# A change to a kernel

A Trainium2 kernel in Tile for eight cores. Each change is traced through the code before it is run; then its result is given, and at the end why.

## The inputs

From the reference program:

~~~python
D_MODEL = 1024
BATCH = 1
SEQ = 1024
DEPTH = 1
MIX_WIDTH = D_MODEL
POOL_WIDTH = MIX_WIDTH // 2
POOL_WINDOWS = (2, 4, 8, 16)
N_POOL_GROUPS = len(POOL_WINDOWS)
POOL_GROUP = POOL_WIDTH // N_POOL_GROUPS
NA_WIDTH = MIX_WIDTH - POOL_WIDTH
NA_HEAD_DIM = 64
NA_HEADS = NA_WIDTH // NA_HEAD_DIM
GRID_W = 64
WIN_ROWS = 8
WIN_COLS = 16
COL_BLOCK = 16
COL_BAND = 2 * WIN_COLS
N_COL_BLOCKS = GRID_W // COL_BLOCK
D_FF = 4 * D_MODEL
IN_WIDTH = POOL_WIDTH + 3 * NA_WIDTH
EPS = 1e-6
kernel_name = "hybrid_pool_neighbourhood_attn_block"
_drawn_inputs = setup_float32
def setup_float32(seed: int = 0) -> dict:
    key = jax.random.key(0)
    ks = jax.random.split(key, 12)
    f32 = jnp.float32
    x = jax.random.normal(ks[0], (BATCH, SEQ, D_MODEL), f32)
    norm_mix_g = 1.0 + 0.02 * jax.random.normal(ks[1], (DEPTH, D_MODEL), f32)
    w_in = jax.random.normal(ks[2], (DEPTH, D_MODEL, IN_WIDTH), f32) * D_MODEL ** -0.5
    w_pool = jax.random.normal(ks[3], (DEPTH, N_POOL_GROUPS, POOL_GROUP, POOL_GROUP), f32) * POOL_GROUP ** -0.5
    pool_scale = 1.0 + 0.1 * jax.random.normal(ks[4], (DEPTH, POOL_WIDTH), f32)
    rpb = 0.5 * jax.random.normal(ks[5], (DEPTH, NA_HEADS, 2 * WIN_ROWS - 1, 2 * WIN_COLS - 1), f32)
    w_out = jax.random.normal(ks[6], (DEPTH, MIX_WIDTH, D_MODEL), f32) * MIX_WIDTH ** -0.5
    norm_mlp_g = 1.0 + 0.02 * jax.random.normal(ks[7], (DEPTH, D_MODEL), f32)
    w_up = jax.random.normal(ks[8], (DEPTH, D_MODEL, D_FF), f32) * D_MODEL ** -0.5
    w_down = jax.random.normal(ks[9], (DEPTH, D_FF, D_MODEL), f32) * D_FF ** -0.5
    final_g = 1.0 + 0.02 * jax.random.normal(ks[10], (D_MODEL,), f32)
    return {"x": x, "norm_mix_g": norm_mix_g, "w_in": w_in, "w_pool": w_pool,
            "pool_scale": pool_scale, "rpb": rpb, "w_out": w_out,
            "norm_mlp_g": norm_mlp_g, "w_up": w_up, "w_down": w_down,
            "final_g": final_g}
def setup_float32(seed=0):
    import zlib
    import numpy as np
    out = dict(_drawn_inputs(seed))
    spreads = {}
    factors = {'norm_mix_g': 4.407, 'norm_mlp_g': 3.445, 'final_g': 2.916}
    for name, (base, spread) in spreads.items():
        noise = np.random.default_rng([zlib.crc32(name.encode()), seed]).standard_normal(out[name].shape)
        drawn = base * np.exp(spread * noise) if base else spread * noise
        out[name] = __import__('jax').numpy.asarray(drawn.astype(out[name].dtype))
    for name, factor in factors.items():
        out[name] = (out[name] * factor).astype(out[name].dtype)
    return out
def setup_inputs():
    return {k: jnp.asarray(v).astype(jnp.bfloat16) for k, v in setup_float32(0).items()}
~~~

## The kernel

This version passes the check below.

~~~python
import numpy as np
import ml_dtypes
import concourse.bass as bass
from concourse import mybir
ALL = ("core_a", "core_b", "hbm")
WINDOWS = (2, 4, 8, 16)
NEG = -1e30
EPS = 1e-6
def input_shard_spec():
    return {"x": (None, ALL, None), "rpb": (None, ALL, None, None)}
def pool_tables():
    T = 1024
    t = np.arange(T)
    tab = np.zeros((4, 128, 5, 128), np.float32)
    for g, w in enumerate(WINDOWS):
        lo = np.clip(t - w // 2, 0, T)
        hi = np.clip(t - w // 2 + w, 0, T)
        s = np.arange(T)[:, None]
        B = ((s >= lo[None]) & (s < hi[None])) / (hi - lo)[None].astype(np.float32)
        B = B - np.eye(T, dtype=np.float32)
        tab[g, :, 0] = B[0:128, 0:128]
        tab[g, :, 1] = B[128:256, 128:256]
        tab[g, :, 2] = B[896:1024, 896:1024]
        tab[g, :, 3] = B[128:256, 256:384]
        tab[g, :, 4] = B[256:384, 128:256]
    return tab.reshape(512, 640).astype(ml_dtypes.bfloat16)
def const_table():
    c = np.zeros((128, 128 + 128 + 64), np.float32)
    c[:, 0:128] = np.eye(128)
    for dc in range(31):
        c[dc, 128 + 78 - dc] = 1.0
    cols = np.arange(64)
    c0 = np.clip(cols - 8, 0, 48)
    ok = (cols[None] >= c0[:, None]) & (cols[None] < c0[:, None] + 16)
    m = np.where(ok, 0.0, NEG)
    c[0:64, 256:320] = m
    c[64:128, 256:320] = m
    return c.astype(ml_dtypes.bfloat16)
def kernel(tc, ins, outs):
    nc = tc.nc
    f32, bf = mybir.dt.float32, mybir.dt.bfloat16
    AF, OP, AX = mybir.ActivationFunctionType, mybir.AluOpType, mybir.AxisListType
    GROUPS = [list(range(8))]
    PE, ACT, DVE, POOL, SP = nc.tensor, nc.scalar, nc.vector, nc.gpsimd, nc.sync
    def after(a, b):
        tc.add_manual_dep(
            a.ins, b.ins.name,
            mybir.DependencyInfo(mybir.DependencyClass.Sync, mybir.DependencyReason.DATA),
            reason="order")
    ctab = nc.inline_tensor(const_table(), name="ctab")
    ptab = nc.inline_tensor(pool_tables(), name="ptab")
    pid = SP.partition_id()
    with tc.sbuf_pool(name="sb", bufs=1) as sb, tc.sbuf_pool(name="wk", bufs=2) as wk:
        x_sb = sb.tile([128, 1024], bf, name="x_sb")
        SP.dma_start(out=x_sb[:], in_=ins["x"][0])
        cst = sb.tile([128, 320], bf, name="cst")
        ACT.dma_start(out=cst[:], in_=ctab[:, :])
        ident = cst[:, 0:128]
        rp = sb.tile([15, 31], bf, name="rp")
        ACT.dma_start(out=rp[:], in_=ins["rpb"][0, 0])
        gv = sb.tile([20, 128], bf, name="gv")
        POOL.dma_start(out=gv[0:8, :], in_=ins["norm_mix_g"][0].rearrange("(a p) -> a p", p=128))
        POOL.dma_start(out=gv[8:16, :], in_=ins["norm_mlp_g"][0].rearrange("(a p) -> a p", p=128))
        POOL.dma_start(out=gv[16:20, :], in_=ins["pool_scale"][0].rearrange("(a p) -> a p", p=128))
        win = ins["w_in"][0].rearrange("(a p) f -> p a f", p=128)
        wqv = sb.tile([128, 2, 8, 128], bf, name="wqv", tag="w4")
        wqk, wvu = wqv[:, 0], wqv[:, 1]
        SP.dma_start(out=wqk[:, :, 0:64], in_=win[:, :, bass.ds(pid * 64 + 512, 64)])
        SP.dma_start(out=wqk[:, :, 64:128], in_=win[:, :, bass.ds(pid * 64 + 1024, 64)])
        SP.dma_start(out=wvu[:, :, 0:64], in_=win[:, :, bass.ds(pid * 64 + 1536, 64)])
        SP.dma_start(out=wvu[:, :, 64:128], in_=win[:, :, bass.ds(pid * 64, 64)])
        B = sb.tile([128, 5, 128], bf, name="B")
        SP.dma_start(out=B[:], in_=ptab[bass.ds((pid // 2) * 128, 128), :].rearrange("p (s t) -> p s t", s=5))
        wpool = sb.tile([64, 8, 128], bf, name="wpool")
        POOL.dma_start(out=wpool[:], in_=ins["w_pool"][0].rearrange("g (h c) d -> c (g h) d", h=2))
        gfin = sb.tile([128, 1024], bf, name="gfin")
        POOL.dma_start(out=gfin[:], in_=ins["final_g"][:].partition_broadcast(128))
        epst = sb.tile([128, 1], f32, name="epst")
        ss = sb.tile([128, 1], f32, name="ss")
        rstd = sb.tile([128, 1], f32, name="rstd")
        h = sb.tile([128, 1024], bf, name="h")
        ACT.activation(h[:], x_sb[:], AF.Square, scale=1.0 / 32, accum_out=ss[:])
        POOL.memset(epst[:], -0.5)
        DVE.tensor_scalar(ss[:], ss[:], EPS, None, OP.add)
        POOL.tensor_tensor(rstd[:], ss[:], epst[:], OP.pow)
        DVE.tensor_scalar(h[:], x_sb[:], rstd[:], None, OP.mult)
        g = sb.tile([128, 20], f32, name="g")
        hT = [sb.tile([128, 4, 128], bf, name=f"hT{i}") for i in range(2)]
        hAt = sb.tile([128, 2, 8, 4, 128], bf, name="hAt", tag="A")
        hA = [hAt[:, i] for i in range(2)]
        T2 = sb.tile([128, 16, 64], bf, name="T2")
        TI = sb.tile([128, 9, 64], bf, name="TI")
        rpT = sb.tile([31, 15], bf, name="rpT")
        qkT = sb.tile([64, 2, 1024], bf, name="qkT", tag="q4")
        qT, kT = qkT[:, 0], qkT[:, 1]
        vt = sb.tile([128, 8, 64], bf, name="vt")
        ut = sb.tile([128, 8, 64], bf, name="ut")
        with tc.psum_pool(name="p1", bufs=1) as pp:
            bps = pp.tile([128, 64, 16], f32, name="bps")
            tps = [pp.tile([128, 4, 128], bf, name=f"tps{i}") for i in range(2)]
            gps = pp.tile([128, 4, 128], bf, name="gps", tag="tps1")
            gp = pp.tile([128, 20], bf, name="gp", tag="tps0")
            PE.transpose(gp[:], gv[:], ident[0:20, 0:20])
            DVE.tensor_copy(g[:], gp[:])
            rps = pp.tile([31, 15], bf, name="rps", tag="tps1")
            PE.transpose(rps[:], rp[:], ident[0:15, 0:15])
            DVE.tensor_copy(rpT[:], rps[:])
            for k in range(64):
                sel = cst[0:31, 128 + 63 - k:128 + 127 - k]
                PE.matmul(bps[0:64, k, 0:15], sel, rpT[:], start=True, stop=True)
                PE.matmul(bps[64:128, k, 1:16], sel, rpT[:], start=True, stop=True)
            DVE.memset(T2[0:64, 15, :], NEG)
            DVE.memset(T2[64:128, 0, :], NEG)
            mask = cst[:, 256:320]
            DVE.tensor_tensor(T2[0:64, 0:15, :], bps[0:64, :, 0:15].rearrange("p k d -> p d k"),
                              mask[0:64].unsqueeze(1).to_broadcast([64, 15, 64]), OP.add)
            DVE.tensor_tensor(T2[64:128, 1:16, :], bps[64:128, :, 1:16].rearrange("p k d -> p d k"),
                              mask[64:128].unsqueeze(1).to_broadcast([64, 15, 64]), OP.add)
            POOL.tensor_copy(TI[:], T2[:, 3:12, :])
            POOL.memset(TI[0:64, 8, :], NEG)
            POOL.memset(TI[64:128, 0, :], NEG)
            POOL.tensor_tensor(wqk, wqk, g[:, 0:8].unsqueeze(2).to_broadcast([128, 8, 128]), OP.mult)
            POOL.tensor_tensor(wvu, wvu, g[:, 0:8].unsqueeze(2).to_broadcast([128, 8, 128]), OP.mult)
            hps = [pp.tile([128, 4, 128], bf, name=f"hps{i}", tag=f"tps{i}") for i in range(2)]
            ev = []
            for i in range(2):
                for a in range(4):
                    PE.transpose(hps[i][:, a, :], h[:, (4 * i + a) * 128:(4 * i + a + 1) * 128], ident)
            DVE.tensor_copy(hT[0][:], hps[0][:])
            last_ev = ACT.copy(hT[1][:], hps[1][:])
            with tc.collective(replica_groups=GROUPS, shared_outs=[hA[0], hA[1]], sems=2) as cc:
                for i in range(2):
                    inc = cc.remote_dma_broadcast_einops(hA[i], hT[i][:], remote_sem=cc.sems[i],
                                                         repeat="R p a t -> S p R a t")
                for i in range(2):
                    cc.wait_inc(cc.sems[i], inc, acquire=[hA[i]])
            qk = pp.tile([128, 2, 512], f32, name="qk")
            vu = pp.tile([128, 8, 128], f32, name="vu")
            for k in range(8):
                i, a = k // 4, k % 4
                for n in range(2):
                    PE.matmul(qk[:, n, :], wqk[:, k, :], hA[i][:, 4 * n:4 * n + 4, a, :], start=(k == 0), stop=(k == 7))
                for j in range(8):
                    PE.matmul(vu[:, j, :], hA[i][:, j, a, :], wvu[:, k, :], start=(k == 0 and j % 4 == 0), stop=(k == 7), skip_group_check=True)
            DVE.tensor_scalar(qT, qk[0:64].rearrange("p n t -> p (n t)"), 0.125, None, OP.mult)
            ACT.copy(kT, qk[64:128].rearrange("p n t -> p (n t)"))
            DVE.tensor_copy(vt[:], vu[:, :, 0:64])
            ACT.copy(ut[:], vu[:, :, 64:128])
        wout = sb.tile([128, 8, 1024], bf, name="wout")
        wo = ins["w_out"][0].rearrange("(a p) f -> p a f", p=128)
        d0 = SP.dma_start(out=wout[:, 0:4], in_=wo[:, 0:4])
        after(d0, last_ev)
        SP.dma_start(out=wout[:, 4:8], in_=wo[:, 4:8])
        wup4 = [sb.tile([128, 2, 8, 512], bf, name=f"wup{i}") for i in range(4)]
        wup = [wup4[i // 2][:, i % 2] for i in range(8)]
        wu = ins["w_up"][0].rearrange("(a p) f -> p a f", p=128)
        for i in range(8):
            for hh in range(2):
                SP.dma_start(out=wup[i][:, :, 256 * hh:256 * hh + 256], in_=wu[:, :, 512 * i + 256 * hh:512 * i + 256 * hh + 256])
        wdn = [sb.tile([128, 4, 1024], bf, name=f"wdn{i}") for i in range(8)]
        wd = ins["w_down"][0].rearrange("(a p) f -> p a f", p=128)
        for i in range(8):
            for hh in range(2):
                SP.dma_start(out=wdn[i][:, 2 * hh:2 * hh + 2], in_=wd[:, 4 * i + 2 * hh:4 * i + 2 * hh + 2])
        OT = sb.tile([64, 8, 128], bf, name="OT")
        Z = sb.tile([128, 9, 128], bf, name="Z")
        pT = sb.tile([64, 8, 128], bf, name="pT")
        Zp = sb.tile([64, 8, 128], bf, name="Zp")
        mixT = sb.tile([128, 4, 128], bf, name="mixT")
        x2 = sb.tile([128, 1024], f32, name="x2", tag="w4")
        x2b = sb.tile([128, 1024], bf, name="x2b", tag="h")
        with tc.psum_pool(name="p2", bufs=1, reuse_waits="tile") as pp:
            for half in range(2):
                pl = pp.tile([64, 4, 128], f32, name="pl", tag="misc", bufs=2)
                for jj in range(4):
                    j = 4 * half + jj
                    mid = 0 if j == 0 else (2 if j == 7 else 1)
                    PE.matmul(pl[:, jj, :], ut[:, j, :], B[:, mid, :], start=True, stop=False, skip_group_check=True)
                    if j > 0:
                        PE.matmul(pl[:, jj, :], ut[:, j - 1, :], B[:, 3, :], start=False, stop=(j == 7), skip_group_check=True)
                    if j < 7:
                        PE.matmul(pl[:, jj, :], ut[:, j + 1, :], B[:, 4, :], start=False, stop=True, skip_group_check=True)
                DVE.tensor_copy(pT[:, 4 * half:4 * half + 4, :], pl[:])
            with tc.collective(replica_groups=GROUPS, shared_outs=[Zp[:]], sems=1) as cc:
                inc = cc.remote_dma_broadcast_einops(Zp[:], pT[:], remote_sem=cc.sems[0], rearrange="R p S t -> S p R t")
                cc.wait_inc(cc.sems[0], inc, acquire=[Zp[:]])
            for j in range(8):
                r = 2 * j
                inter = 4 <= r <= 11
                k0 = min(max(r - 4, 0), 8) * 64
                nk = 576 if inter else 512
                S = pp.tile([128, 1024], f32, name="S", tag="S", bufs=2)
                PE.matmul(S[:, 0:512], qT[:, 128 * j:128 * j + 128], kT[:, k0:k0 + 512], start=True, stop=True)
                if inter:
                    PE.matmul(S[:, 512:576], qT[:, 128 * j:128 * j + 128], kT[:, k0 + 512:k0 + 576], start=True, stop=True)
                if inter:
                    bias = TI[:].rearrange("p a b -> p (a b)")
                else:
                    o = k0 // 64 - r + 7
                    bias = T2[:, o:o + 8, :].rearrange("p a b -> p (a b)")
                Sb = wk.tile([128, 576], f32, name="Sb")
                DVE.tensor_tensor(Sb[:, 0:nk], S[:, 0:nk], bias, OP.add)
                nmax = wk.tile([128, 1], f32, name="nmax")
                DVE.tensor_reduce(nmax[:], Sb[:, 0:nk], AX.X, OP.max, negate=True)
                P = wk.tile([128, 576], bf, name="P")
                sm = wk.tile([128, 1], f32, name="sm")
                ACT.activation(P[:, 0:nk], Sb[:, 0:nk], AF.Exp, bias=nmax[:], accum_out=sm[:])
                rec = wk.tile([128, 1], f32, name="rec")
                DVE.reciprocal(rec[:], sm[:])
                pt = pp.tile([128, 5, 128], bf, name="pt", tag="pt", bufs=2)
                for c in range(4):
                    PE.transpose(pt[:, c, :], P[:, 128 * c:128 * c + 128], ident)
                if inter:
                    PE.transpose(pt[0:64, 4, :], P[:, 512:576], ident)
                PT = wk.tile([128, 5, 128], bf, name="PT")
                ACT.copy(PT[:, 0:4], pt[:, 0:4])
                if inter:
                    DVE.tensor_copy(PT[0:64, 4], pt[0:64, 4])
                O = pp.tile([128, 64], f32, name="O", tag="misc", bufs=2)
                v0 = k0 // 128
                for c in range(4):
                    PE.matmul(O[:], PT[:, c, :], vt[:, v0 + c, :], start=(c == 0), stop=(c == 3 and not inter))
                if inter:
                    PE.matmul(O[:], PT[0:64, 4, :], vt[0:64, v0 + 4, :], start=False, stop=True)
                Ob = wk.tile([128, 64], bf, name="Ob")
                DVE.tensor_scalar(Ob[:], O[:], rec[:], None, OP.mult)
                ot = pp.tile([64, 128], bf, name="ot", tag="misc", bufs=2)
                PE.transpose(ot[:], Ob[:], ident)
                DVE.tensor_copy(OT[:, j, :], ot[:])
            with tc.collective(replica_groups=GROUPS, shared_outs=[Z[0:64, 1:9], Z[64:128, 0:8]], sems=1) as cc:
                inc = cc.remote_dma_broadcast_einops(Z[0:64, 1:9], OT[:], remote_sem=cc.sems[0], rearrange="R p S t -> S p R t")
                inc += cc.remote_dma_broadcast_einops(Z[64:128, 0:8], OT[:], remote_sem=cc.sems[0], rearrange="R p S t -> S p R t")
                cc.wait_inc(cc.sems[0], inc, acquire=[Z[0:64, 1:9], Z[64:128, 0:8]])
        with tc.psum_pool(name="p3", bufs=1, reuse_waits="tile") as pp:
            mx = pp.tile([128, 4, 128], f32, name="mx")
            for gi in range(4):
                for hh in range(2):
                    PE.matmul(mx[:, gi, :], wpool[:, 2 * gi + hh, :], Zp[:, 2 * gi + hh, :], start=(hh == 0), stop=(hh == 1), skip_group_check=True)
            DVE.tensor_tensor(mixT[:], mx[:], g[:, 16:20].unsqueeze(2).to_broadcast([128, 4, 128]), OP.mult)
            xp = pp.tile([128, 2, 512], f32, name="xp")
            for n in range(2):
                for gi in range(4):
                    PE.matmul(xp[:, n, :], mixT[:, gi, :], wout[:, gi, 512 * n:512 * n + 512], start=(gi == 0), stop=False)
            for n in range(2):
                for i in range(4):
                    PE.matmul(xp[:, n, :], Z[:, 2 * i + 1, :], wout[:, 4 + i, 512 * n:512 * n + 512], start=False, stop=(i == 3))
            for n in range(2):
                DVE.tensor_tensor(x2b[:, 512 * n:512 * n + 512], xp[:, n, :], x_sb[:, 512 * n:512 * n + 512], OP.add)
            for n in range(2):
                DVE.tensor_tensor(x2[:, 512 * n:512 * n + 512], xp[:, n, :], x_sb[:, 512 * n:512 * n + 512], OP.add)
            h2T = sb.tile([128, 8, 128], bf, name="h2T", tag="pT")
            junk = sb.tile([128, 1024], bf, name="junk", tag="wpool")
            for n in range(2):
                tp = pp.tile([128, 4, 128], bf, name="tp", bufs=2)
                for a in range(4):
                    PE.transpose(tp[:, a, :], x2b[:, 512 * n + 128 * a:512 * n + 128 * a + 128], ident)
                DVE.tensor_tensor(h2T[:, 4 * n:4 * n + 4, :], tp[:], g[:, 8 + 4 * n:12 + 4 * n].unsqueeze(2).to_broadcast([128, 4, 128]), OP.mult)
            ss2 = sb.tile([128, 1], f32, name="ss2")
            r2 = sb.tile([128, 1], f32, name="r2")
            ACT.activation(junk[:], x2[:], AF.Square, scale=1.0 / 32, accum_out=ss2[:])
            DVE.tensor_scalar(ss2[:], ss2[:], EPS, None, OP.add)
            DVE.reciprocal(r2[:], ss2[:])
            hid = sb.tile([128, 32, 128], bf, name="hid", tag="A")
            for i in range(8):
                up = pp.tile([128, 4, 128], f32, name="up", bufs=2)
                for f in range(4):
                    for k in range(8):
                        PE.matmul(up[:, f, :], wup[i][:, k, 128 * f:128 * f + 128], h2T[:, k, :], start=(k == 0), stop=(k == 7), skip_group_check=True)
                hs = hid[:, 4 * i:4 * i + 4, :].rearrange("p a t -> p (a t)")
                uv = up[:].rearrange("p a t -> p (a t)")
                rl = wk.tile([128, 512], bf, name="rl")
                ACT.activation(rl[:], uv, AF.Relu)
                DVE.scalar_tensor_tensor(hs, uv, 0.0, rl[:], OP.max, OP.mult)
            yp = pp.tile([128, 2, 512], f32, name="yp", tag="xp")
            for f in range(32):
                for n in range(2):
                    PE.matmul(yp[:, n, :], hid[:, f, :], wdn[f // 4][:, f % 4, 512 * n:512 * n + 512], start=(f == 0), stop=(f == 31))
            x3 = sb.tile([128, 1024], f32, name="x3", tag="q4")
            ss3 = sb.tile([128, 2], f32, name="ss3")
            for n in range(2):
                sl = slice(512 * n, 512 * n + 512)
                DVE.scalar_tensor_tensor(x3[:, sl], yp[:, n, :], r2[:], x2[:, sl], OP.mult, OP.add)
                ACT.activation(junk[:, sl], x3[:, sl], AF.Square, scale=1.0 / 32, accum_out=ss3[:, n:n + 1])
            s3 = sb.tile([128, 1], f32, name="s3")
            DVE.tensor_tensor(s3[:], ss3[:, 0:1], ss3[:, 1:2], OP.add)
            r3 = sb.tile([128, 1], f32, name="r3")
            DVE.tensor_scalar(s3[:], s3[:], EPS, None, OP.add)
            POOL.tensor_tensor(r3[:], s3[:], epst[:], OP.pow)
            fin = sb.tile([128, 1024], bf, name="fin", tag="T2")
            DVE.scalar_tensor_tensor(fin[:], x3[:], r3[:], gfin[:], OP.mult, OP.mult)
            fa = sb.tile([128, 8, 1024], bf, name="fa", tag="wup0")
            with tc.collective(replica_groups=GROUPS, shared_outs=[fa[:]], sems=1) as cc:
                inc = cc.remote_dma_broadcast_einops(fa[:], fin[:], remote_sem=cc.sems[0], repeat="R p f -> S p R f")
                cc.wait_inc(cc.sems[0], inc, acquire=[fa[:]])
            SP.dma_start(out=outs[0][0].rearrange("(r p) f -> p r f", p=128), in_=fa[:])
~~~

## The check

Each version is built for the chip and then run in the instruction-level simulator with its race detector on. The run must end, and the outputs must be finite and agree with the reference within bounds. A version can fail by a data race, a semaphore race, a deadlock, NaN or inf, wrong values, a read of memory that it has not written, or a refusal by the build. The simulator fills memory that was never written with NaN and refuses most reads of bytes that still belong to an earlier tile. Tile gives a tile its slot at its first write; tiles of one tag take their slots in the order in which the code first writes them, while other ready work may be reordered; a deadlock over slots is found when the kernel is built. The race detector takes semaphore waits and drains, with what follows from them, as order. Queue order serves between TensorE's matmuls and transposes, except in the row-tile case below; on another engine it does not order a compute instruction's write after an earlier compute instruction's read, whatever the distance. It also counts as data races, when nothing orders them, two engines on one PSUM bank and 32-partition quadrant, reads included; two matmuls from different row tiles of one tiling mode into one bank and quadrant; and two Pool instructions in which different Q7 cores both read or both write the same 16 partitions, the cores being counted from each operand's start partition. A wait on an engine's compute instruction covers its earlier compute instructions. Most reads of SBUF or PSUM bytes last written under another tensor's name are refused, padding included.

## Change 1, to the kernel above

~~~diff
--- before.py
+++ after.py
@@ -6,6 +6,7 @@
 WINDOWS = (2, 4, 8, 16)
 NEG = -1e30
 EPS = 1e-6
+BAND = (0, 8, 24, 32)
 def input_shard_spec():
     return {"x": (None, ALL, None), "rpb": (None, ALL, None, None)}
 def pool_tables():
@@ -24,22 +25,30 @@
         tab[g, :, 3] = B[128:256, 256:384]
         tab[g, :, 4] = B[256:384, 128:256]
     return tab.reshape(512, 640).astype(ml_dtypes.bfloat16)
+def mask_table():
+    m = np.zeros((8, 16, 2, 3, 12, 32), np.float32)
+    r = np.arange(8)
+    for hb in range(2):
+        qr = 8 * hb + r
+        r0 = np.clip(qr - 4, 0, 8)
+        kr = 4 * hb + np.arange(12)
+        rok = (kr[None] >= r0[:, None]) & (kr[None] < r0[:, None] + 8)
+        for p, jb in enumerate((0, 1, 3)):
+            qc = 16 * jb + np.arange(16)
+            c0 = np.clip(qc - 8, 0, 48)
+            kc = BAND[jb] + np.arange(32)
+            cok = (kc[None] >= c0[:, None]) & (kc[None] < c0[:, None] + 16)
+            ok = rok[:, None, :, None] & cok[None, :, None, :]
+            m[:, :, hb, p] = np.where(ok, 0.0, NEG)
+    return m.reshape(128, 6 * 384).astype(ml_dtypes.bfloat16)
 def const_table():
-    c = np.zeros((128, 128 + 128 + 64), np.float32)
-    c[:, 0:128] = np.eye(128)
-    for dc in range(31):
-        c[dc, 128 + 78 - dc] = 1.0
-    cols = np.arange(64)
-    c0 = np.clip(cols - 8, 0, 48)
-    ok = (cols[None] >= c0[:, None]) & (cols[None] < c0[:, None] + 16)
-    m = np.where(ok, 0.0, NEG)
-    c[0:64, 256:320] = m
-    c[64:128, 256:320] = m
-    return c.astype(ml_dtypes.bfloat16)
+    e = np.eye(128, dtype=np.float32)
+    c = [e] + [e.reshape(128, 2, 64)[:, :, b:b + 32].reshape(128, 64) for b in BAND]
+    return np.concatenate(c, 1).astype(ml_dtypes.bfloat16)
 def kernel(tc, ins, outs):
     nc = tc.nc
-    f32, bf = mybir.dt.float32, mybir.dt.bfloat16
-    AF, OP, AX = mybir.ActivationFunctionType, mybir.AluOpType, mybir.AxisListType
+    f32, bf, f32r = mybir.dt.float32, mybir.dt.bfloat16, mybir.dt.float32r
+    AF, OP, AX, ET = mybir.ActivationFunctionType, mybir.AluOpType, mybir.AxisListType, mybir.EngineType
     GROUPS = [list(range(8))]
     PE, ACT, DVE, POOL, SP = nc.tensor, nc.scalar, nc.vector, nc.gpsimd, nc.sync
     def after(a, b):
@@ -49,244 +58,283 @@
             reason="order")
     ctab = nc.inline_tensor(const_table(), name="ctab")
     ptab = nc.inline_tensor(pool_tables(), name="ptab")
+    mtab = nc.inline_tensor(mask_table(), name="mtab")
+    rpd = nc.dram_tensor("rpd", [24, 64], bf)
     pid = SP.partition_id()
-    with tc.sbuf_pool(name="sb", bufs=1) as sb, tc.sbuf_pool(name="wk", bufs=2) as wk:
+    with tc.sbuf_pool(name="sb", bufs=1) as sb, tc.sbuf_pool(name="wk", bufs=2) as wk, \
+            tc.manual_schedule(engines={ET.PE, ET.Activation, ET.DVE, ET.Pool, ET.SP}):
         x_sb = sb.tile([128, 1024], bf, name="x_sb")
         SP.dma_start(out=x_sb[:], in_=ins["x"][0])
-        cst = sb.tile([128, 320], bf, name="cst")
+        cst = sb.tile([128, 384], bf, name="cst")
         ACT.dma_start(out=cst[:], in_=ctab[:, :])
         ident = cst[:, 0:128]
-        rp = sb.tile([15, 31], bf, name="rp")
-        ACT.dma_start(out=rp[:], in_=ins["rpb"][0, 0])
-        gv = sb.tile([20, 128], bf, name="gv")
-        POOL.dma_start(out=gv[0:8, :], in_=ins["norm_mix_g"][0].rearrange("(a p) -> a p", p=128))
-        POOL.dma_start(out=gv[8:16, :], in_=ins["norm_mlp_g"][0].rearrange("(a p) -> a p", p=128))
-        POOL.dma_start(out=gv[16:20, :], in_=ins["pool_scale"][0].rearrange("(a p) -> a p", p=128))
+        gB = sb.tile([128, 1024], bf, name="gB", tag="wpool")
+        SP.dma_start(out=gB[:], in_=ins["norm_mix_g"][:].partition_broadcast(128).rearrange("p a d -> p (a d)"))
+        pad = sb.tile([24, 64], bf, name="pad")
+        mhalf = sb.tile([128, 1], f32, name="mhalf")
+        DVE.memset(pad[:], 0.0)
+        DVE.memset(mhalf[:], -0.5)
+        POOL.dma_start(out=pad[4:19, 16:47], in_=ins["rpb"][0, 0])
+        gv = sb.tile([12, 128], bf, name="gv")
+        POOL.dma_start(out=gv[0:8, :], in_=ins["norm_mlp_g"][0].rearrange("(a p) -> a p", p=128))
+        POOL.dma_start(out=gv[8:12, :], in_=ins["pool_scale"][0].rearrange("(a p) -> a p", p=128))
+        POOL.dma_start(out=rpd[:, :], in_=pad[:])
         win = ins["w_in"][0].rearrange("(a p) f -> p a f", p=128)
-        wqv = sb.tile([128, 2, 8, 128], bf, name="wqv", tag="w4")
+        wqv = sb.tile([128, 2, 8, 128], bf, name="wqv")
         wqk, wvu = wqv[:, 0], wqv[:, 1]
         SP.dma_start(out=wqk[:, :, 0:64], in_=win[:, :, bass.ds(pid * 64 + 512, 64)])
         SP.dma_start(out=wqk[:, :, 64:128], in_=win[:, :, bass.ds(pid * 64 + 1024, 64)])
         SP.dma_start(out=wvu[:, :, 0:64], in_=win[:, :, bass.ds(pid * 64 + 1536, 64)])
         SP.dma_start(out=wvu[:, :, 64:128], in_=win[:, :, bass.ds(pid * 64, 64)])
-        B = sb.tile([128, 5, 128], bf, name="B")
-        SP.dma_start(out=B[:], in_=ptab[bass.ds((pid // 2) * 128, 128), :].rearrange("p (s t) -> p s t", s=5))
-        wpool = sb.tile([64, 8, 128], bf, name="wpool")
-        POOL.dma_start(out=wpool[:], in_=ins["w_pool"][0].rearrange("g (h c) d -> c (g h) d", h=2))
-        gfin = sb.tile([128, 1024], bf, name="gfin")
-        POOL.dma_start(out=gfin[:], in_=ins["final_g"][:].partition_broadcast(128))
-        epst = sb.tile([128, 1], f32, name="epst")
+        bt = sb.tile([128, 6, 12, 32], bf, name="bt", tag="bt")
+        SP.dma_start(out=bt[:], in_=mtab[:, :].rearrange("p (s a b) -> p s a b", s=6, a=12))
         ss = sb.tile([128, 1], f32, name="ss")
         rstd = sb.tile([128, 1], f32, name="rstd")
         h = sb.tile([128, 1024], bf, name="h")
+        xg = sb.tile([128, 1024], f32, name="xg", tag="f4")
         ACT.activation(h[:], x_sb[:], AF.Square, scale=1.0 / 32, accum_out=ss[:])
-        POOL.memset(epst[:], -0.5)
+        DVE.tensor_tensor(xg[:], x_sb[:], gB[:], OP.mult)
         DVE.tensor_scalar(ss[:], ss[:], EPS, None, OP.add)
-        POOL.tensor_tensor(rstd[:], ss[:], epst[:], OP.pow)
-        DVE.tensor_scalar(h[:], x_sb[:], rstd[:], None, OP.mult)
-        g = sb.tile([128, 20], f32, name="g")
-        hT = [sb.tile([128, 4, 128], bf, name=f"hT{i}") for i in range(2)]
-        hAt = sb.tile([128, 2, 8, 4, 128], bf, name="hAt", tag="A")
-        hA = [hAt[:, i] for i in range(2)]
-        T2 = sb.tile([128, 16, 64], bf, name="T2")
-        TI = sb.tile([128, 9, 64], bf, name="TI")
-        rpT = sb.tile([31, 15], bf, name="rpT")
-        qkT = sb.tile([64, 2, 1024], bf, name="qkT", tag="q4")
-        qT, kT = qkT[:, 0], qkT[:, 1]
+        POOL.tensor_tensor(rstd[:], ss[:], mhalf[:], OP.pow)
+        DVE.tensor_scalar(h[:, 0:512], xg[:, 0:512], rstd[:], None, OP.mult)
+        ACT.activation(h[:, 512:1024], xg[:, 512:1024], AF.Copy, scale=rstd[:])
+        g = sb.tile([128, 12], f32, name="g")
+        hT = sb.tile([128, 4, 2, 128], bf, name="hT", tag="hT")
+        hAt = sb.tile([128, 4, 8, 2, 128], bf, name="hAt", tag="A")
+        U = sb.tile([128, 16, 48], bf, name="U")
+        qT = sb.tile([64, 8, 128], f32r, name="qT", tag="q4")
+        kT = sb.tile([64, 16, 64], f32r, name="kT", tag="f4")
         vt = sb.tile([128, 8, 64], bf, name="vt")
+        vb = sb.tile([128, 4, 4, 64], bf, name="vb", tag="hT")
         ut = sb.tile([128, 8, 64], bf, name="ut")
-        with tc.psum_pool(name="p1", bufs=1) as pp:
-            bps = pp.tile([128, 64, 16], f32, name="bps")
-            tps = [pp.tile([128, 4, 128], bf, name=f"tps{i}") for i in range(2)]
-            gps = pp.tile([128, 4, 128], bf, name="gps", tag="tps1")
-            gp = pp.tile([128, 20], bf, name="gp", tag="tps0")
-            PE.transpose(gp[:], gv[:], ident[0:20, 0:20])
-            DVE.tensor_copy(g[:], gp[:])
-            rps = pp.tile([31, 15], bf, name="rps", tag="tps1")
-            PE.transpose(rps[:], rp[:], ident[0:15, 0:15])
-            DVE.tensor_copy(rpT[:], rps[:])
-            for k in range(64):
-                sel = cst[0:31, 128 + 63 - k:128 + 127 - k]
-                PE.matmul(bps[0:64, k, 0:15], sel, rpT[:], start=True, stop=True)
-                PE.matmul(bps[64:128, k, 1:16], sel, rpT[:], start=True, stop=True)
-            DVE.memset(T2[0:64, 15, :], NEG)
-            DVE.memset(T2[64:128, 0, :], NEG)
-            mask = cst[:, 256:320]
-            DVE.tensor_tensor(T2[0:64, 0:15, :], bps[0:64, :, 0:15].rearrange("p k d -> p d k"),
-                              mask[0:64].unsqueeze(1).to_broadcast([64, 15, 64]), OP.add)
-            DVE.tensor_tensor(T2[64:128, 1:16, :], bps[64:128, :, 1:16].rearrange("p k d -> p d k"),
-                              mask[64:128].unsqueeze(1).to_broadcast([64, 15, 64]), OP.add)
-            POOL.tensor_copy(TI[:], T2[:, 3:12, :])
-            POOL.memset(TI[0:64, 8, :], NEG)
-            POOL.memset(TI[64:128, 0, :], NEG)
-            POOL.tensor_tensor(wqk, wqk, g[:, 0:8].unsqueeze(2).to_broadcast([128, 8, 128]), OP.mult)
-            POOL.tensor_tensor(wvu, wvu, g[:, 0:8].unsqueeze(2).to_broadcast([128, 8, 128]), OP.mult)
-            hps = [pp.tile([128, 4, 128], bf, name=f"hps{i}", tag=f"tps{i}") for i in range(2)]
-            ev = []
-            for i in range(2):
-                for a in range(4):
-                    PE.transpose(hps[i][:, a, :], h[:, (4 * i + a) * 128:(4 * i + a + 1) * 128], ident)
-            DVE.tensor_copy(hT[0][:], hps[0][:])
-            last_ev = ACT.copy(hT[1][:], hps[1][:])
-            with tc.collective(replica_groups=GROUPS, shared_outs=[hA[0], hA[1]], sems=2) as cc:
-                for i in range(2):
-                    inc = cc.remote_dma_broadcast_einops(hA[i], hT[i][:], remote_sem=cc.sems[i],
-                                                         repeat="R p a t -> S p R a t")
-                for i in range(2):
-                    cc.wait_inc(cc.sems[i], inc, acquire=[hA[i]])
-            qk = pp.tile([128, 2, 512], f32, name="qk")
-            vu = pp.tile([128, 8, 128], f32, name="vu")
-            for k in range(8):
-                i, a = k // 4, k % 4
-                for n in range(2):
-                    PE.matmul(qk[:, n, :], wqk[:, k, :], hA[i][:, 4 * n:4 * n + 4, a, :], start=(k == 0), stop=(k == 7))
-                for j in range(8):
-                    PE.matmul(vu[:, j, :], hA[i][:, j, a, :], wvu[:, k, :], start=(k == 0 and j % 4 == 0), stop=(k == 7), skip_group_check=True)
-            DVE.tensor_scalar(qT, qk[0:64].rearrange("p n t -> p (n t)"), 0.125, None, OP.mult)
-            ACT.copy(kT, qk[64:128].rearrange("p n t -> p (n t)"))
-            DVE.tensor_copy(vt[:], vu[:, :, 0:64])
-            ACT.copy(ut[:], vu[:, :, 64:128])
-        wout = sb.tile([128, 8, 1024], bf, name="wout")
-        wo = ins["w_out"][0].rearrange("(a p) f -> p a f", p=128)
-        d0 = SP.dma_start(out=wout[:, 0:4], in_=wo[:, 0:4])
-        after(d0, last_ev)
-        SP.dma_start(out=wout[:, 4:8], in_=wo[:, 4:8])
-        wup4 = [sb.tile([128, 2, 8, 512], bf, name=f"wup{i}") for i in range(4)]
-        wup = [wup4[i // 2][:, i % 2] for i in range(8)]
-        wu = ins["w_up"][0].rearrange("(a p) f -> p a f", p=128)
-        for i in range(8):
-            for hh in range(2):
-                SP.dma_start(out=wup[i][:, :, 256 * hh:256 * hh + 256], in_=wu[:, :, 512 * i + 256 * hh:512 * i + 256 * hh + 256])
-        wdn = [sb.tile([128, 4, 1024], bf, name=f"wdn{i}") for i in range(8)]
-        wd = ins["w_down"][0].rearrange("(a p) f -> p a f", p=128)
-        for i in range(8):
-            for hh in range(2):
-                SP.dma_start(out=wdn[i][:, 2 * hh:2 * hh + 2], in_=wd[:, 4 * i + 2 * hh:4 * i + 2 * hh + 2])
         OT = sb.tile([64, 8, 128], bf, name="OT")
         Z = sb.tile([128, 9, 128], bf, name="Z")
         pT = sb.tile([64, 8, 128], bf, name="pT")
         Zp = sb.tile([64, 8, 128], bf, name="Zp")
+        wout = sb.tile([128, 8, 1024], bf, name="wout")
+        wup4 = [sb.tile([128, 2, 8, 512], bf, name=f"wup{i}") for i in range(4)]
+        wup = [wup4[i // 2][:, i % 2] for i in range(8)]
+        wdn = [sb.tile([128, 4, 1024], bf, name=f"wdn{i}") for i in range(8)]
+        wo = ins["w_out"][0].rearrange("(a p) f -> p a f", p=128)
+        wu = ins["w_up"][0].rearrange("(a p) f -> p a f", p=128)
+        wd = ins["w_down"][0].rearrange("(a p) f -> p a f", p=128)
+        chunks = [(wout[:, 2 * i:2 * i + 2], wo[:, 2 * i:2 * i + 2]) for i in range(4)]
+        for i in range(16):
+            hh = i % 2
+            chunks.append((wup[i // 2][:, :, 256 * hh:256 * hh + 256], wu[:, :, 256 * i:256 * i + 256]))
+        for i in range(16):
+            chunks.append((wdn[i // 2][:, 2 * (i % 2):2 * (i % 2) + 2], wd[:, 2 * i:2 * i + 2]))
+        chunks = iter(chunks)
+        def bulk(n, ev=None):
+            for _ in range(n):
+                o, s = next(chunks)
+                d = SP.dma_start(out=o, in_=s)
+                if ev is not None:
+                    after(d, ev)
+        cm = tc.collective(replica_groups=GROUPS, sems=6,
+                           shared_outs=[hAt[:], Zp[:], Z[0:64, 1:9], Z[64:128, 0:8]])
+        cc = cm.__enter__()
+        with tc.psum_pool(name="p1", bufs=1) as pp:
+            hps = [pp.tile([128, 2, 128], bf, name=f"hps{i}") for i in range(4)]
+            for i in range(4):
+                for a in range(2):
+                    PE.transpose(hps[i][:, a, :], h[:, (2 * i + a) * 128:(2 * i + a + 1) * 128], ident)
+                ev = DVE.tensor_copy(hT[:, i], hps[i][:]) if i < 2 else ACT.copy(hT[:, i], hps[i][:])
+            for i in range(4):
+                inc = cc.remote_dma_broadcast_einops(hAt[:, i], hT[:, i], remote_sem=cc.sems[i],
+                                                     repeat="R p a t -> S p R a t")
+            for i in range(4):
+                cc.wait_inc(cc.sems[i], inc, acquire=[hAt[:, i]])
+            gp = pp.tile([128, 12], bf, name="gp", tag="hps0")
+            PE.transpose(gp[:], gv[:], ident[0:12, 0:12])
+            DVE.tensor_copy(g[:], gp[:])
+            for r in range(8):
+                src = bass.AP(tensor=rpd, offset=(7 - r) * 64 + 15, ap=[[-1, 16], [64, 16], [1, 48]])
+                d = SP.dma_start(out=U[16 * r:16 * r + 16], in_=src)
+                after(d, ev)
+            B = sb.tile([128, 5, 128], bf, name="B")
+            SP.dma_start(out=B[:], in_=ptab[bass.ds((pid // 2) * 128, 128), :].rearrange("p (s t) -> p s t", s=5))
+            wpool = sb.tile([64, 8, 128], bf, name="wpool")
+            bulk(4)
+            for gi in range(4):
+                SP.dma_start(out=wpool[:, 2 * gi:2 * gi + 2], in_=ins["w_pool"][0, gi].rearrange("(h c) d -> c h d", h=2))
+            qk = pp.tile([128, 2, 512], f32, name="qk")
+            vu = pp.tile([128, 8, 128], f32, name="vu")
+            for k in range(8):
+                i, a = k // 2, k % 2
+                for n in range(2):
+                    m = PE.matmul(qk[:, n, :], wqk[:, k, :], hAt[:, i, 4 * n:4 * n + 4, a, :], start=(k == 0), stop=(k == 7))
+                if k == 0:
+                    bulk(2, m)
+                if k == 4:
+                    bulk(2, m)
+                for j in range(8):
+                    PE.matmul(vu[:, j, :], hAt[:, i, j, a, :], wvu[:, k, :], start=(k == 0 and j % 4 == 0), stop=(k == 7), skip_group_check=True)
+            for hb in range(2):
+                DVE.tensor_scalar(qT[:, 4 * hb:4 * hb + 4].rearrange("p j (r c) -> p j r c", r=8),
+                                  qk[0:64, hb].rearrange("p (r j c) -> p j r c", r=8, j=4), 0.125, None, OP.mult)
+                ACT.copy(kT[:, 8 * hb:8 * hb + 8], qk[64:128, hb].rearrange("p (r c) -> p r c", r=8))
+            for s in range(6):
+                hb, pt_ = s // 3, s % 3
+                e = DVE
+                e.tensor_tensor(bt[:, s], bt[:, s], U[:, (4, 0)[hb]:(16, 12)[hb], (16, 8, 0)[pt_]:(48, 40, 32)[pt_]], OP.add)
+            ACT.copy(vt[:], vu[:, :, 0:64])
+            ACT.copy(ut[:], vu[:, :, 64:128])
         mixT = sb.tile([128, 4, 128], bf, name="mixT")
-        x2 = sb.tile([128, 1024], f32, name="x2", tag="w4")
-        x2b = sb.tile([128, 1024], bf, name="x2b", tag="h")
         with tc.psum_pool(name="p2", bufs=1, reuse_waits="tile") as pp:
-            for half in range(2):
-                pl = pp.tile([64, 4, 128], f32, name="pl", tag="misc", bufs=2)
+            S, P, sm, rec, pt, PT, O, Ob, ot = ({} for _ in range(9))
+            def fA(j):
+                hb, jb = j // 4, j % 4
+                S[j] = pp.tile([128, 384], f32, name="S", tag="S", bufs=3)
+                PE.matmul(S[j][:], qT[:, j, :],
+                          kT[:, 4 * hb:4 * hb + 12, BAND[jb]:BAND[jb] + 32], start=True, stop=False)
+                m = PE.matmul(S[j][:], ident, bt[:, 3 * hb + (0, 1, 1, 2)[jb]].rearrange("p a b -> p (a b)"), start=False, stop=True)
+                if 1 <= j <= 6:
+                    bulk(1, m)
+            def fM(j):
+                nm = wk.tile([128, 1], f32, name="nm", bufs=3)
+                DVE.tensor_reduce(nm[:], S[j][:], AX.X, OP.max, negate=True)
+                P[j] = wk.tile([128, 384], bf, name="P", bufs=3)
+                sm[j] = wk.tile([128, 1], f32, name="sm", bufs=3)
+                ACT.activation(P[j][:], S[j][:], AF.Exp, bias=nm[:], accum_out=sm[j][:])
+            def fB(j):
+                pt[j] = pp.tile([128, 3, 128], bf, name="pt", tag="pt", bufs=2)
+                for c in range(3):
+                    PE.transpose(pt[j][:, c, :], P[j][:, 128 * c:128 * c + 128], ident)
+            def fBc(j):
+                PT[j] = wk.tile([128, 3, 128], bf, name="PT", bufs=2)
+                ACT.copy(PT[j][:], pt[j][:])
+            def fR(j):
+                rec[j] = wk.tile([128, 1], f32, name="rec", bufs=3)
+                DVE.reciprocal(rec[j][:], sm[j][:])
+            def fC(j):
+                hb, jb = j // 4, j % 4
+                O[j] = pp.tile([128, 64], f32, name="O", tag="misc", bufs=2)
+                for c in range(3):
+                    PE.matmul(O[j][:], PT[j][:, c, :], vb[:, jb, hb + c, :], start=(c == 0), stop=(c == 2))
+                Ob[j] = wk.tile([128, 64], bf, name="Ob")
+                DVE.tensor_scalar(Ob[j][:], O[j][:], rec[j][:], None, OP.mult)
+            def fD(j):
+                hb, jb = j // 4, j % 4
+                ot[j] = pp.tile([64, 128], bf, name="ot", tag="misc", bufs=2)
+                PE.transpose(ot[j][:], Ob[j][:], ident)
+                o = OT[:, 4 * hb:4 * hb + 4].rearrange("p s (r c) -> p s r c", r=2)[:, :, :, 16 * jb:16 * jb + 16]
+                DVE.tensor_copy(o, ot[j][:].rearrange("p (s r c) -> p s r c", s=4, r=2))
+            def pooled(half):
+                pl = pp.tile([64, 4, 128], f32, name="pl", tag="pl", bufs=1)
                 for jj in range(4):
                     j = 4 * half + jj
                     mid = 0 if j == 0 else (2 if j == 7 else 1)
-                    PE.matmul(pl[:, jj, :], ut[:, j, :], B[:, mid, :], start=True, stop=False, skip_group_check=True)
+                    PE.matmul(pl[:, jj, :], ut[:, j, :], B[:, mid, :], start=(jj == 0), stop=False, skip_group_check=True)
                     if j > 0:
                         PE.matmul(pl[:, jj, :], ut[:, j - 1, :], B[:, 3, :], start=False, stop=(j == 7), skip_group_check=True)
                     if j < 7:
                         PE.matmul(pl[:, jj, :], ut[:, j + 1, :], B[:, 4, :], start=False, stop=True, skip_group_check=True)
-                DVE.tensor_copy(pT[:, 4 * half:4 * half + 4, :], pl[:])
-            with tc.collective(replica_groups=GROUPS, shared_outs=[Zp[:]], sems=1) as cc:
-                inc = cc.remote_dma_broadcast_einops(Zp[:], pT[:], remote_sem=cc.sems[0], rearrange="R p S t -> S p R t")
-                cc.wait_inc(cc.sems[0], inc, acquire=[Zp[:]])
-            for j in range(8):
-                r = 2 * j
-                inter = 4 <= r <= 11
-                k0 = min(max(r - 4, 0), 8) * 64
-                nk = 576 if inter else 512
-                S = pp.tile([128, 1024], f32, name="S", tag="S", bufs=2)
-                PE.matmul(S[:, 0:512], qT[:, 128 * j:128 * j + 128], kT[:, k0:k0 + 512], start=True, stop=True)
-                if inter:
-                    PE.matmul(S[:, 512:576], qT[:, 128 * j:128 * j + 128], kT[:, k0 + 512:k0 + 576], start=True, stop=True)
-                if inter:
-                    bias = TI[:].rearrange("p a b -> p (a b)")
-                else:
-                    o = k0 // 64 - r + 7
-                    bias = T2[:, o:o + 8, :].rearrange("p a b -> p (a b)")
-                Sb = wk.tile([128, 576], f32, name="Sb")
-                DVE.tensor_tensor(Sb[:, 0:nk], S[:, 0:nk], bias, OP.add)
-                nmax = wk.tile([128, 1], f32, name="nmax")
-                DVE.tensor_reduce(nmax[:], Sb[:, 0:nk], AX.X, OP.max, negate=True)
-                P = wk.tile([128, 576], bf, name="P")
-                sm = wk.tile([128, 1], f32, name="sm")
-                ACT.activation(P[:, 0:nk], Sb[:, 0:nk], AF.Exp, bias=nmax[:], accum_out=sm[:])
-                rec = wk.tile([128, 1], f32, name="rec")
-                DVE.reciprocal(rec[:], sm[:])
-                pt = pp.tile([128, 5, 128], bf, name="pt", tag="pt", bufs=2)
-                for c in range(4):
-                    PE.transpose(pt[:, c, :], P[:, 128 * c:128 * c + 128], ident)
-                if inter:
-                    PE.transpose(pt[0:64, 4, :], P[:, 512:576], ident)
-                PT = wk.tile([128, 5, 128], bf, name="PT")
-                ACT.copy(PT[:, 0:4], pt[:, 0:4])
-                if inter:
-                    DVE.tensor_copy(PT[0:64, 4], pt[0:64, 4])
-                O = pp.tile([128, 64], f32, name="O", tag="misc", bufs=2)
-                v0 = k0 // 128
-                for c in range(4):
-                    PE.matmul(O[:], PT[:, c, :], vt[:, v0 + c, :], start=(c == 0), stop=(c == 3 and not inter))
-                if inter:
-                    PE.matmul(O[:], PT[0:64, 4, :], vt[0:64, v0 + 4, :], start=False, stop=True)
-                Ob = wk.tile([128, 64], bf, name="Ob")
-                DVE.tensor_scalar(Ob[:], O[:], rec[:], None, OP.mult)
-                ot = pp.tile([64, 128], bf, name="ot", tag="misc", bufs=2)
-                PE.transpose(ot[:], Ob[:], ident)
-                DVE.tensor_copy(OT[:, j, :], ot[:])
-            with tc.collective(replica_groups=GROUPS, shared_outs=[Z[0:64, 1:9], Z[64:128, 0:8]], sems=1) as cc:
-                inc = cc.remote_dma_broadcast_einops(Z[0:64, 1:9], OT[:], remote_sem=cc.sems[0], rearrange="R p S t -> S p R t")
-                inc += cc.remote_dma_broadcast_einops(Z[64:128, 0:8], OT[:], remote_sem=cc.sems[0], rearrange="R p S t -> S p R t")
-                cc.wait_inc(cc.sems[0], inc, acquire=[Z[0:64, 1:9], Z[64:128, 0:8]])
+                (DVE.tensor_copy if half else ACT.copy)(pT[:, 4 * half:4 * half + 4, :], pl[:])
+            fA(0)
+            fA(1)
+            fM(0)
+            for b in range(4):
+                if b % 2 == 0:
+                    vps = pp.tile([128, 2, 256], f32, name="vps", tag="misc", bufs=2)
+                for par in range(2):
+                    PE.matmul(vps[64 * par:64 * par + 64, b % 2, :], cst[:, 128 + 64 * b:192 + 64 * b],
+                              vt[:, par::2, :], start=(b % 2 == 0), stop=True, skip_group_check=True)
+                if b % 2 == 1:
+                    o = vb[:, b - 1:b + 1].rearrange("p b g c -> p b (g c)")
+                    (DVE.tensor_copy if b == 1 else ACT.copy)(o, vps[:])
+            fM(1)
+            for s in range(10):
+                if s < 8:
+                    fB(s)
+                    fR(s)
+                if s + 2 < 8:
+                    fA(s + 2)
+                    fM(s + 2)
+                if s < 8:
+                    fBc(s)
+                if 1 <= s < 9:
+                    fC(s - 1)
+                if s >= 2:
+                    fD(s - 2)
+                if s == 2:
+                    pooled(0)
+                if s == 3:
+                    pooled(1)
+                    inc = cc.remote_dma_broadcast_einops(Zp[:], pT[:], remote_sem=cc.sems[4], rearrange="R p S t -> S p R t")
+                    cc.wait_inc(cc.sems[4], inc, acquire=[Zp[:]])
+            inc = cc.remote_dma_broadcast_einops(Z[0:64, 1:9], OT[:], remote_sem=cc.sems[5], rearrange="R p S t -> S p R t")
+            inc += cc.remote_dma_broadcast_einops(Z[64:128, 0:8], OT[:], remote_sem=cc.sems[5], rearrange="R p S t -> S p R t")
+            trig = cc.last_trigger
+            cc.wait_inc(cc.sems[5], inc, acquire=[Z[0:64, 1:9], Z[64:128, 0:8]])
+        cm.__exit__(None, None, None)
+        gfin = sb.tile([128, 1024], bf, name="gfin", tag="bt")
+        x2 = sb.tile([128, 1024], f32, name="x2", tag="q4")
+        x2b = sb.tile([128, 1024], bf, name="x2b", tag="h")
+        h2T = sb.tile([128, 8, 128], bf, name="h2T", tag="pT")
         with tc.psum_pool(name="p3", bufs=1, reuse_waits="tile") as pp:
-            mx = pp.tile([128, 4, 128], f32, name="mx")
+            mx = pp.tile([128, 4, 128], f32, name="mx", tag="up", bufs=2)
             for gi in range(4):
                 for hh in range(2):
                     PE.matmul(mx[:, gi, :], wpool[:, 2 * gi + hh, :], Zp[:, 2 * gi + hh, :], start=(hh == 0), stop=(hh == 1), skip_group_check=True)
-            DVE.tensor_tensor(mixT[:], mx[:], g[:, 16:20].unsqueeze(2).to_broadcast([128, 4, 128]), OP.mult)
+            DVE.tensor_tensor(mixT[:], mx[:], g[:, 8:12].unsqueeze(2).to_broadcast([128, 4, 128]), OP.mult)
             xp = pp.tile([128, 2, 512], f32, name="xp")
             for n in range(2):
+                PE.matmul(xp[:, n, :], ident, x_sb[:, 512 * n:512 * n + 512], start=True, stop=False)
                 for gi in range(4):
-                    PE.matmul(xp[:, n, :], mixT[:, gi, :], wout[:, gi, 512 * n:512 * n + 512], start=(gi == 0), stop=False)
+                    PE.matmul(xp[:, n, :], mixT[:, gi, :], wout[:, gi, 512 * n:512 * n + 512], start=False, stop=False)
             for n in range(2):
                 for i in range(4):
-                    PE.matmul(xp[:, n, :], Z[:, 2 * i + 1, :], wout[:, 4 + i, 512 * n:512 * n + 512], start=False, stop=(i == 3))
-            for n in range(2):
-                DVE.tensor_tensor(x2b[:, 512 * n:512 * n + 512], xp[:, n, :], x_sb[:, 512 * n:512 * n + 512], OP.add)
-            for n in range(2):
-                DVE.tensor_tensor(x2[:, 512 * n:512 * n + 512], xp[:, n, :], x_sb[:, 512 * n:512 * n + 512], OP.add)
-            h2T = sb.tile([128, 8, 128], bf, name="h2T", tag="pT")
-            junk = sb.tile([128, 1024], bf, name="junk", tag="wpool")
+                    m = PE.matmul(xp[:, n, :], Z[:, 2 * i + 1, :], wout[:, 4 + i, 512 * n:512 * n + 512], start=False, stop=(i == 3))
+                if n == 0:
+                    bulk(22, m)
+                    SP.dma_start(out=gfin[:], in_=ins["final_g"][:].partition_broadcast(128))
+            DVE.tensor_copy(x2b[:, 0:512], xp[:, 0, :])
+            ACT.copy(x2b[:, 512:1024], xp[:, 1, :])
             for n in range(2):
                 tp = pp.tile([128, 4, 128], bf, name="tp", bufs=2)
                 for a in range(4):
                     PE.transpose(tp[:, a, :], x2b[:, 512 * n + 128 * a:512 * n + 128 * a + 128], ident)
-                DVE.tensor_tensor(h2T[:, 4 * n:4 * n + 4, :], tp[:], g[:, 8 + 4 * n:12 + 4 * n].unsqueeze(2).to_broadcast([128, 4, 128]), OP.mult)
+                if n == 0:
+                    DVE.tensor_tensor(h2T[:, 0:4, :], tp[:], g[:, 0:4].unsqueeze(2).to_broadcast([128, 4, 128]), OP.mult)
+                else:
+                    for a in range(4):
+                        ACT.activation(h2T[:, 4 + a, :], tp[:, a, :], AF.Copy, scale=g[:, 4 + a:5 + a])
             ss2 = sb.tile([128, 1], f32, name="ss2")
             r2 = sb.tile([128, 1], f32, name="r2")
+            junk = sb.tile([128, 1024], bf, name="junk", tag="Zp")
+            DVE.tensor_copy(x2[:], xp[:].rearrange("p a b -> p (a b)"))
             ACT.activation(junk[:], x2[:], AF.Square, scale=1.0 / 32, accum_out=ss2[:])
             DVE.tensor_scalar(ss2[:], ss2[:], EPS, None, OP.add)
             DVE.reciprocal(r2[:], ss2[:])
             hid = sb.tile([128, 32, 128], bf, name="hid", tag="A")
             for i in range(8):
-                up = pp.tile([128, 4, 128], f32, name="up", bufs=2)
-                for f in range(4):
-                    for k in range(8):
-                        PE.matmul(up[:, f, :], wup[i][:, k, 128 * f:128 * f + 128], h2T[:, k, :], start=(k == 0), stop=(k == 7), skip_group_check=True)
+                up = pp.tile([128, 4, 128], f32, name="up", tag="up", bufs=2)
+                for kh in range(2):
+                    for f in range(4):
+                        for k in range(4 * kh, 4 * kh + 4):
+                            PE.matmul(up[:, f, :], wup[i][:, k, 128 * f:128 * f + 128], h2T[:, k, :],
+                                      start=(k == 0 and f == 0), stop=(k == 7), skip_group_check=True)
                 hs = hid[:, 4 * i:4 * i + 4, :].rearrange("p a t -> p (a t)")
                 uv = up[:].rearrange("p a t -> p (a t)")
                 rl = wk.tile([128, 512], bf, name="rl")
                 ACT.activation(rl[:], uv, AF.Relu)
                 DVE.scalar_tensor_tensor(hs, uv, 0.0, rl[:], OP.max, OP.mult)
-            yp = pp.tile([128, 2, 512], f32, name="yp", tag="xp")
+            yp = pp.tile([128, 2, 512], f32, name="yp")
             for f in range(32):
                 for n in range(2):
                     PE.matmul(yp[:, n, :], hid[:, f, :], wdn[f // 4][:, f % 4, 512 * n:512 * n + 512], start=(f == 0), stop=(f == 31))
-            x3 = sb.tile([128, 1024], f32, name="x3", tag="q4")
+            x3 = sb.tile([128, 1024], f32, name="x3", tag="f4")
             ss3 = sb.tile([128, 2], f32, name="ss3")
             for n in range(2):
                 sl = slice(512 * n, 512 * n + 512)
                 DVE.scalar_tensor_tensor(x3[:, sl], yp[:, n, :], r2[:], x2[:, sl], OP.mult, OP.add)
                 ACT.activation(junk[:, sl], x3[:, sl], AF.Square, scale=1.0 / 32, accum_out=ss3[:, n:n + 1])
             s3 = sb.tile([128, 1], f32, name="s3")
-            DVE.tensor_tensor(s3[:], ss3[:, 0:1], ss3[:, 1:2], OP.add)
+            DVE.scalar_tensor_tensor(s3[:], ss3[:, 0:1], EPS, ss3[:, 1:2], OP.add, OP.add)
             r3 = sb.tile([128, 1], f32, name="r3")
-            DVE.tensor_scalar(s3[:], s3[:], EPS, None, OP.add)
-            POOL.tensor_tensor(r3[:], s3[:], epst[:], OP.pow)
-            fin = sb.tile([128, 1024], bf, name="fin", tag="T2")
+            POOL.tensor_tensor(r3[:], s3[:], mhalf[:], OP.pow)
+            fin = sb.tile([128, 1024], bf, name="fin", tag="OT")
             DVE.scalar_tensor_tensor(fin[:], x3[:], r3[:], gfin[:], OP.mult, OP.mult)
             fa = sb.tile([128, 8, 1024], bf, name="fa", tag="wup0")
             with tc.collective(replica_groups=GROUPS, shared_outs=[fa[:]], sems=1) as cc:
~~~

### Trace

1. Hunks in order.
 - `BAND`, `mask_table`, new `const_table`: masks [128,2304], `cst` [128,384].
 - Preamble: f32r, `rpd` DRAM scratch [24,64], `manual_schedule` on five engines.
 - Loads: `gB` (tag wpool), `pad`, `mhalf`, `gv` now 12 rows, `bt`.
 - Norm: `xg` (tag f4), `h` halved over DVE and ACT.
 - Tiles: `hT` (tag hT, shared with `vb`), `hAt` (tag A), `U`, `qT` (q4), `kT` (f4); 36 weight chunks through `bulk`.
 - One collective with 6 semaphores, opened before p1 and closed after p2.
 - p1: `hps0..3`, `gp`, `qk`, `vu`; p2: S, pt, misc, pl; p3: up, xp, tp, yp.
 - Tail: `gfin` (bt), `x2` (q4), `junk` (Zp), `x3` (f4), `fin` (OT).

2. Bias indices. The `U` load gives U[16r+c, a, k] = rpd[7-r+a, 15-c+k]. The wanted rpb row is kr-qr+7, stored at pad row kr-qr+11. With kr=4hb+m and qr=8hb+r this is m-4hb-r+11, so a=m+4-4hb: slices 4:16 and 0:12, as written. Columns: the pad column is kc-qc+31, so k = k'+BAND-16jb+16 = 16, 8, 8, 0 for jb 0..3, which are the slice starts. The largest row is 22 of 24 and the largest column 62 of 64. `pad` is zeroed in full by `DVE.memset` before the rpb DMA, so no unwritten byte is loaded.

3. Does the band cover the windows? For jb=1 the keys run from 8 to 38 inside 8..39; jb=2 from 24 to 54 inside 24..55; jb=0 from 0 to 22; jb=3 from 40 to 63. Rows: hb=0 reaches row 10 of 0..11; hb=1 runs from 4 to 15. Every query keeps its 16 by 8 keys, and masked entries are finite at -1e30, so 0 times the mask in the identity matmul gives no NaN.

4. V regrouping. The selector block b holds (t, band+k), 64 columns. For `par`, the output partition is 64par+32t+k and group g comes from `vt[:, par::2, :]`, tile 2g+par, row 4g+2par+t. Partition order is therefore row-in-four times 32 plus column, matching P's 384 = 12×32 cut in three. `vb[:, jb, hb + c]` begins at row 4hb, as `kT[:, 4 * hb:4 * hb + 12` does. The output side `(s r c)` with s=4, r=2 gives token tile 4hb+s and column 16jb+c. Indices agree.

5. Written-bits. vps: `start=(b % 2 == 0)` on each half clears its own two quadrants; the odd b writes columns 256..511 with clear bits and overwrites. pl: jj=0 starts, jj=1..3 overwrite clear columns, then add. up: f=0,k=0 clears the bank, f=1..3 overwrite. The Trainium skill, in its PSUM page, states that a matmul without `first_mm` overwrites where the bit is clear, which is what all three need. mx starts per gi, after the previous gi is complete, and clearing bits does not clear data.

6. PSUM space. p1: 4+2+2=8. p2: S 3 (1536 B each), pt 2, misc 2, pl 1 = 8. p3: up 2, xp 2, tp 2, yp 2 = 8. All fit.

7. SBUF in bytes, padded to 32: from `x_sb` through `Zp` with shared tags counted once, 54816. wout 16384, wup 65536 and wdn 65536 bring 202272. B 1280, mixT 1024 and five small tiles 160 give 204736. wk: nm, sm, rec 288, P 2304, PT 1536, Ob 256, rl 2048 = 6432. The total is 211168 against about 208 KiB, so about 1,600 remain.

8. Could program order with these slots deadlock? At s=0: fB(0), fR(0), fA(2), fM(2), fBc(0). At s=1: pt[1], S[3] after S[0] was read in fM(0), PT[1], O[0]. At s=2: O[1], Ob[1], then ot[0] reading Ob[0]; Ob has 2 slots. Steady s: PT[s] is written while PT[s-1] is still to be read, 2 slots; rec[s] and rec[s-1], 3 slots; P[s+2] against P[s], 3 slots. misc runs vps, vps, O0, O1, ot0, O2, ot1, each predecessor's reader being earlier in program order. At s=9 only fD(7). No cycle among these.

9. `bulk` count: 4+2+2, six from `1 <= j <= 6`, then 22: 36, and 4+16+16=36 chunks. Every weight chunk is issued before its first reader in program order. The SP waits name earlier matmuls, so the queue moves.

10. Mixed row sizes in S: the f32r matmul has K=64, the identity one K=128, into one bank. Both are TensorE and have different tiling modes; the race concerns different row tiles of one mode. Both f32r operands were produced as f32r by DVE and ACT, 384 columns ≤ 512.

11. DRAM `rpd`: written by `POOL.dma_start(out=rpd[:, :]`, read through `bass.AP(tensor=rpd, ...)` on SP. Is the read ordered? `after(d, ev)` names the ACT copy of hT[3]; that chain passes the POOL pow, issued after the DMA. The Trainium skill, in its DMA page, says only the full completion semaphore shows the data has landed, so issue order gives nothing. The order must come from the builder's tracking of the DRAM handle, which the AP does carry. No printed line shows that it fails; this stays open.

12. `vb` takes the slot of `hT` while the collective is still open. Its writes at b=1 and b=3 must follow the local sends' reads of `hT`. A received count shows arrivals only, but the sends are recorded readers of `hT`, so the release has to cover them; the internals are not printed. `junk` and `hid` are written after every arrival into Zp and hAt was waited for, and `h2T` takes the slot of `pT`, whose send is likewise a recorded reader.

13. Bank sharing in the tail: DVE reads xp bank 0 while ACT reads bank 1, then DVE copies both for x2; the builder serialises same-bank pairs on different engines. `ACT.activation(..., AF.Copy, scale=...)` takes a [128,1] fp32 scale, which ACTIVATE supports. `s3` sums both halves plus EPS. The gain moved from wqk/wvu to `xg`, so the product is unchanged.

14. Weighing: indices, bits, banks, slots and bytes close. The riskiest new access is the `U` read of `rpd`; the line that should close it is `tensor=rpd` in its AP, giving the builder the handle the POOL DMA wrote. Second is `vb` over `hT`. If either is untracked the first failure would be a data race; the forecast is that the version passes.

Verdict before the run: it passes the check (chance of passing: 66 in 100).

### Result

The version was refused by the build.

~~~text
ValueError: I-195: neuron-cc cannot compile the DMA traced at kernel.py:178. Its source access pattern on rpd is [[-1, 16], [64, 16], [1, 48]] ([step, count] in elements, after Bass reshaped it to match the other side), starting at element 463. Dim 0 has a step of -1, and only a later dim may step backwards through DRAM. Issue one DMA for each step of dim 0, or copy in forward order and reorder afterwards (a matmul with a flipped identity reverses the partitions of finite values).
~~~

## Trying a fix

The message refuses the DMA from `rpd` with source pattern [[-1, 16], [64, 16], [1, 48]] starting at element 463. The line `src = bass.AP(...)` sets it off: at r=0 its offset is 7*64+15 = 463, and its `[-1, 16]` walks the 16 query columns of one row backwards in dim 0, where only forward steps are allowed. All eight r build the same pattern. Step 2 checked the indices, not the direction. A repair must read forward and still give query column c the pad column 15-c+k. Loading c'=15-c forward reverses each group of 16 partitions. The mask must then be stored in the same reversed order, and the bias matmul can restore the order with a blockwise flipped identity in place of `ident`. This leaves `qT` and the output layout alone.

~~~diff
--- before.py
+++ after.py
@@ -35,5 +35,5 @@
         rok = (kr[None] >= r0[:, None]) & (kr[None] < r0[:, None] + 8)
         for p, jb in enumerate((0, 1, 3)):
-            qc = 16 * jb + np.arange(16)
+            qc = 16 * jb + 15 - np.arange(16)
             c0 = np.clip(qc - 8, 0, 48)
             kc = BAND[jb] + np.arange(32)
@@ -45,4 +45,5 @@
     e = np.eye(128, dtype=np.float32)
     c = [e] + [e.reshape(128, 2, 64)[:, :, b:b + 32].reshape(128, 64) for b in BAND]
+    c.append(e.reshape(8, 16, 128)[:, ::-1].reshape(128, 128))
     return np.concatenate(c, 1).astype(ml_dtypes.bfloat16)
 def kernel(tc, ins, outs):
@@ -66,5 +67,5 @@
         x_sb = sb.tile([128, 1024], bf, name="x_sb")
         SP.dma_start(out=x_sb[:], in_=ins["x"][0])
-        cst = sb.tile([128, 384], bf, name="cst")
+        cst = sb.tile([128, 512], bf, name="cst")
         ACT.dma_start(out=cst[:], in_=ctab[:, :])
         ident = cst[:, 0:128]
@@ -150,5 +151,5 @@
             DVE.tensor_copy(g[:], gp[:])
             for r in range(8):
-                src = bass.AP(tensor=rpd, offset=(7 - r) * 64 + 15, ap=[[-1, 16], [64, 16], [1, 48]])
+                src = bass.AP(tensor=rpd, offset=(7 - r) * 64, ap=[[1, 16], [64, 16], [1, 48]])
                 d = SP.dma_start(out=U[16 * r:16 * r + 16], in_=src)
                 after(d, ev)
@@ -189,5 +190,5 @@
                 PE.matmul(S[j][:], qT[:, j, :],
                           kT[:, 4 * hb:4 * hb + 12, BAND[jb]:BAND[jb] + 32], start=True, stop=False)
-                m = PE.matmul(S[j][:], ident, bt[:, 3 * hb + (0, 1, 1, 2)[jb]].rearrange("p a b -> p (a b)"), start=False, stop=True)
+                m = PE.matmul(S[j][:], cst[:, 384:512], bt[:, 3 * hb + (0, 1, 1, 2)[jb]].rearrange("p a b -> p (a b)"), start=False, stop=True)
                 if 1 <= j <= 6:
                     bulk(1, m)
~~~

Every step of the source is now positive; the last element at r=0 is 448+15+960+47 = 1470, inside 1536. The flip is symmetric and exact, and -1e30 is finite, so each query gets its own bias. `cst` grows by 256 bytes against about 1,600 free by the trace's count. What stays open is what the refusal hid: the order of the `rpd` write and read, the slot of `vb` over `hT`, and other build rules. The version probably passes. Chance of passing: 72 in 100.

The patched version passed the check.

The run confirms that the build accepts the forward pattern and that the outputs agree with the reference; the patched version was not run on a chip. The patch cures the fault for the check and keeps the whole change. It gives up 256 bytes of `cst` per partition. No run tested a hunk alone. Another place to mend is the query order: keep the forward load and the reversed mask, reverse the queries in the write of `qT` and restore them in the copy into `OT`.

## Why change 1 failed

The rule comes from the message: in DRAM only a later dim may step backwards. Dim 0 of this source runs over query columns because it fills the partitions of `U`, and the pad column falls as the query column rises. Before the change no DMA stepped backwards: `rp` was loaded in forward order, and the `sel` matmuls into `bps` put the columns in place.

On a chip. The build refuses this version, so no program exists and nothing reaches a chip.

The trace in hindsight. What step 2 states is true, but it left out a question. It turned the pattern into "U[16r+c, a, k] = rpd[7-r+a, 15-c+k]" and checked rows, columns and bounds, all correctly, without asking whether a DMA source may have -1 as its leading step. Step 11 returned to the same `bass.AP` and asked only about ordering. Step 14 picked the right access, the `U` read of `rpd`, but expected a data race if it failed; its forecast of a pass was wrong.

The printed line shows the step in dim 0, and it is the only hand-built DRAM pattern in the change, so its legality was worth a question of its own; the exact rule was known only from the message.

Steps 11 and 12 left two doubts open. The patched version keeps `tensor=rpd` and `vb` under tag `hT`, and the check reported no race on either. The byte total in step 7 and the chunk count in step 9 recount correctly.

To carry over. When a change adds a hand-built DRAM access pattern to a DMA, check the sign of dim 0's step as well as the addresses: by this message a backward step is allowed only in a later dim, so either issue one DMA for each step of dim 0, or load in forward order and reverse afterwards, for example with a matmul by a flipped identity on finite values. Any table added before the reversal must be stored in the same reversed order.
